# Attention probabilities: TensorE transposes replaced by VectorE 32×32 block transposes and a DRAM round trip, with new score, probability and output layouts

A Trainium2 kernel in Tile, reviewed for correctness before it was run.

## The reference

~~~python
import math
import jax, jax.numpy as jnp
from jax import lax
import numpy as np
D_MODEL = 1024
BATCH = 1
SEQ = 512
DEPTH = 1
HEAD_DIM = 64
N_ATT_HEADS = 12
ATT_WIDTH = N_ATT_HEADS * HEAD_DIM
DILATED_PATTERNS = ((128, 1), (512, 4), (2048, 16))
ATT_BLOCK = 128
SSM_EXPAND = 2
SSM_INNER = SSM_EXPAND * D_MODEL
SSM_HEAD_DIM = 64
SSM_HEADS = SSM_INNER // SSM_HEAD_DIM
SSM_GROUPS = 8
SSM_STATE = 128
SSM_CONV = 4
SSM_CHUNK = 128
CONV_DIM = SSM_INNER + 2 * SSM_GROUPS * SSM_STATE
FFN_HIDDEN = 4 * D_MODEL
N_BRANCHES = 2
IN_SPLITS = (ATT_WIDTH, ATT_WIDTH, ATT_WIDTH, SSM_INNER, CONV_DIM, SSM_HEADS, N_BRANCHES * D_MODEL)
IN_PROJ_WIDTH = sum(IN_SPLITS)
RMS_EPS = 1e-6
kernel_name = "hybrid_dilated_attn_mamba2_gated_block"
def rmsnorm(x, w):
    x32 = x.astype(jnp.float32)
    y = x32 * lax.rsqrt(jnp.mean(x32 * x32, axis=-1, keepdims=True) + RMS_EPS)
    return (y * w.astype(jnp.float32)).astype(x.dtype)
def alibi_slopes(n):
    def pow2(m):
        start = 2.0 ** (-8.0 / m)
        return [start ** (i + 1) for i in range(m)]
    if (n & (n - 1)) == 0:
        s = pow2(n)
    else:
        c = 2 ** int(math.floor(math.log2(n)))
        s = pow2(c) + pow2(2 * c)[0::2][: n - c]
    return jnp.asarray(np.array(s, dtype=np.float32))
def dilated_window_attention(q, k, v, slopes, window, dilation):
    b, s, h, dh = q.shape
    band = window // dilation
    blk = ATT_BLOCK
    span = dilation * blk
    s_pad = -(-s // span) * span
    pad = ((0, 0), (0, s_pad - s), (0, 0), (0, 0))
    q, k, v = [jnp.pad(t, pad) for t in (q, k, v)]
    nb = s_pad // span
    qb = q.reshape(b, nb, blk, dilation, h, dh)
    kb = k.reshape(b, nb, blk, dilation, h, dh)
    vb = v.reshape(b, nb, blk, dilation, h, dh)
    def with_prev(t):
        prev = jnp.concatenate([jnp.zeros_like(t[:, :1]), t[:, :-1]], axis=1)
        return jnp.concatenate([prev, t], axis=2)
    kk, vv = with_prev(kb), with_prev(vb)
    scores = jnp.einsum('bnirhd,bnjrhd->bnrhij', qb, kk,
                        preferred_element_type=jnp.float32) * (dh ** -0.5)
    i_idx = jnp.arange(blk)[:, None]
    j_idx = jnp.arange(2 * blk)[None, :]
    dist = blk + i_idx - j_idx
    n_idx = jnp.arange(nb)[:, None, None]
    valid = (dist >= 0) & (dist <= band) & ((n_idx > 0) | (j_idx >= blk))
    bias = -slopes[:, None, None] * (dist * dilation).astype(jnp.float32)
    scores = scores + bias[None, None, None]
    scores = jnp.where(valid[None, :, None, None], scores, -jnp.inf)
    m = jnp.max(scores, axis=-1, keepdims=True)
    p = jnp.exp(scores - m)
    l = jnp.sum(p, axis=-1)
    o = jnp.einsum('bnrhij,bnjrhd->bnirhd', p, vv.astype(jnp.float32))
    l_t = jnp.transpose(l, (0, 1, 4, 2, 3))
    m_t = jnp.transpose(m[..., 0], (0, 1, 4, 2, 3))
    o = o / l_t[..., None]
    o = o.reshape(b, s_pad, h, dh)[:, :s]
    return o, m_t.reshape(b, s_pad, h)[:, :s], l_t.reshape(b, s_pad, h)[:, :s]
def ssd_chunked(x, dt, a, bmat, cmat):
    b, s, g, hg, p = x.shape
    n = bmat.shape[-1]
    ch = SSM_CHUNK
    s_pad = -(-s // ch) * ch
    padlen = s_pad - s
    x = jnp.pad(x.astype(jnp.float32), ((0, 0), (0, padlen), (0, 0), (0, 0), (0, 0)))
    dt = jnp.pad(dt, ((0, 0), (0, padlen), (0, 0), (0, 0)))
    bmat = jnp.pad(bmat.astype(jnp.float32), ((0, 0), (0, padlen), (0, 0), (0, 0)))
    cmat = jnp.pad(cmat.astype(jnp.float32), ((0, 0), (0, padlen), (0, 0), (0, 0)))
    c = s_pad // ch
    xd = (x * dt[..., None]).reshape(b, c, ch, g, hg, p)
    la = jnp.moveaxis((dt * a).reshape(b, c, ch, g, hg), 2, -1)
    bc = bmat.reshape(b, c, ch, g, n)
    cc = cmat.reshape(b, c, ch, g, n)
    a_cs = jnp.cumsum(la, axis=-1)
    tril = jnp.tril(jnp.ones((ch, ch), dtype=bool))
    decay = jnp.exp(jnp.where(tril, a_cs[..., :, None] - a_cs[..., None, :], -jnp.inf))
    cb = jnp.einsum('bclgn,bcsgn->bcgls', cc, bc)
    y_diag = jnp.einsum('bcghls,bcsghp->bclghp', cb[:, :, :, None] * decay, xd)
    decay_states = jnp.exp(a_cs[..., -1:] - a_cs)
    states = jnp.einsum('bclgn,bcghl,bclghp->bcghpn', bc, decay_states, xd)
    chunk_decay = jnp.exp(a_cs[..., -1])
    def step(hstate, inp):
        st, dec = inp
        return hstate * dec[..., None, None] + st, hstate
    init = jnp.zeros((b, g, hg, p, n), jnp.float32)
    _, prev = lax.scan(step, init, (jnp.moveaxis(states, 1, 0), jnp.moveaxis(chunk_decay, 1, 0)))
    prev = jnp.moveaxis(prev, 0, 1)
    y_off = jnp.einsum('bclgn,bcghpn,bcghl->bclghp', cc, prev, jnp.exp(a_cs))
    return (y_diag + y_off).reshape(b, s_pad, g, hg, p)[:, :s]
def mamba2_mixer(z, xbc, dt_raw, conv_w, conv_b, dt_bias, a_log, d_skip, norm_w):
    b, s, _ = z.shape
    hg = SSM_HEADS // SSM_GROUPS
    xbc = lax.conv_general_dilated(xbc, conv_w[:, None, :], window_strides=(1,),
                                   padding=[(SSM_CONV - 1, 0)],
                                   dimension_numbers=('NWC', 'WIO', 'NWC'),
                                   feature_group_count=CONV_DIM) + conv_b
    xbc = jax.nn.silu(xbc)
    xs, bm, cm = jnp.split(xbc, [SSM_INNER, SSM_INNER + SSM_GROUPS * SSM_STATE], axis=-1)
    xh = xs.reshape(b, s, SSM_GROUPS, hg, SSM_HEAD_DIM)
    bm = bm.reshape(b, s, SSM_GROUPS, SSM_STATE)
    cm = cm.reshape(b, s, SSM_GROUPS, SSM_STATE)
    dt = jax.nn.softplus((dt_raw + dt_bias).astype(jnp.float32)).reshape(b, s, SSM_GROUPS, hg)
    a = -jnp.exp(a_log.astype(jnp.float32)).reshape(SSM_GROUPS, hg)
    y = ssd_chunked(xh, dt, a, bm, cm)
    y = y + d_skip.astype(jnp.float32).reshape(SSM_GROUPS, hg)[:, :, None] * xh.astype(jnp.float32)
    y = y.reshape(b, s, SSM_INNER) * jax.nn.silu(z.astype(jnp.float32))
    yg = y.reshape(b, s, SSM_GROUPS, SSM_INNER // SSM_GROUPS)
    yg = yg * lax.rsqrt(jnp.mean(yg * yg, axis=-1, keepdims=True) + RMS_EPS)
    y = yg.reshape(b, s, SSM_INNER) * norm_w.astype(jnp.float32)
    return y.astype(z.dtype)
def setup_inputs(seed: int = 0) -> dict:
    key = jax.random.key(seed)
    ks = jax.random.split(key, 20)
    f32 = jnp.float32
    def nrm(k, shape, scale):
        return jax.random.normal(k, shape, f32) * scale
    def gain(k, width):
        return 1.0 + 0.05 * jax.random.normal(k, (DEPTH, width), f32)
    dt0 = jnp.exp(jax.random.uniform(ks[7], (DEPTH, SSM_HEADS), f32,
                                     math.log(1e-3), math.log(1e-1)))
    return {
        "x": jax.random.normal(ks[0], (BATCH, SEQ, D_MODEL), f32),
        "norm_mix_pre_w": gain(ks[1], D_MODEL),
        "w_in": nrm(ks[2], (DEPTH, D_MODEL, IN_PROJ_WIDTH), D_MODEL ** -0.5),
        "b_gate": nrm(ks[3], (DEPTH, N_BRANCHES * D_MODEL), 0.02),
        "conv_w": nrm(ks[4], (DEPTH, SSM_CONV, CONV_DIM), SSM_CONV ** -0.5),
        "conv_b": nrm(ks[5], (DEPTH, CONV_DIM), 0.02),
        "dt_bias": dt0 + jnp.log(-jnp.expm1(-dt0)),
        "a_log": jnp.log(jax.random.uniform(ks[8], (DEPTH, SSM_HEADS), f32, 1.0, 16.0)),
        "d_skip": 1.0 + 0.1 * jax.random.normal(ks[9], (DEPTH, SSM_HEADS), f32),
        "ssm_norm_w": gain(ks[10], SSM_INNER),
        "w_att_proj": nrm(ks[11], (DEPTH, ATT_WIDTH, D_MODEL), ATT_WIDTH ** -0.5),
        "w_ssm_proj": nrm(ks[12], (DEPTH, SSM_INNER, D_MODEL), SSM_INNER ** -0.5),
        "w_out": nrm(ks[13], (DEPTH, D_MODEL, D_MODEL), D_MODEL ** -0.5),
        "norm_mix_post_w": gain(ks[14], D_MODEL),
        "norm_ffn_pre_w": gain(ks[15], D_MODEL),
        "w_up": nrm(ks[16], (DEPTH, D_MODEL, FFN_HIDDEN), D_MODEL ** -0.5),
        "w_down": nrm(ks[17], (DEPTH, FFN_HIDDEN, D_MODEL), FFN_HIDDEN ** -0.5),
        "norm_ffn_post_w": gain(ks[18], D_MODEL),
    }
def reference(x, norm_mix_pre_w, w_in, b_gate, conv_w, conv_b, dt_bias, a_log, d_skip,
              ssm_norm_w, w_att_proj, w_ssm_proj, w_out, norm_mix_post_w, norm_ffn_pre_w,
              w_up, w_down, norm_ffn_post_w):
    b, s, _ = x.shape
    slopes = alibi_slopes(N_ATT_HEADS)
    offsets = [int(o) for o in np.cumsum(IN_SPLITS)[:-1]]
    h = x
    for layer in range(DEPTH):
        u = rmsnorm(h, norm_mix_pre_w[layer])
        proj = u @ w_in[layer]
        q, k, v, z, xbc, dt_raw, gate_logits = jnp.split(proj, offsets, axis=-1)
        q = q.reshape(b, s, N_ATT_HEADS, HEAD_DIM)
        k = k.reshape(b, s, N_ATT_HEADS, HEAD_DIM)
        v = v.reshape(b, s, N_ATT_HEADS, HEAD_DIM)
        outs, maxes, dens = [], [], []
        for window, dilation in DILATED_PATTERNS:
            o_g, m_g, l_g = dilated_window_attention(q, k, v, slopes, window, dilation)
            outs.append(o_g)
            maxes.append(m_g)
            dens.append(l_g)
        m_all = jnp.stack(maxes)
        wts = jnp.exp(m_all - jnp.max(m_all, axis=0, keepdims=True)) * jnp.stack(dens)
        att = jnp.sum(wts[..., None] * jnp.stack(outs), axis=0) / jnp.sum(wts, axis=0)[..., None]
        att = att.reshape(b, s, ATT_WIDTH).astype(x.dtype) @ w_att_proj[layer]
        ssm = mamba2_mixer(z, xbc, dt_raw, conv_w[layer], conv_b[layer], dt_bias[layer],
                           a_log[layer], d_skip[layer], ssm_norm_w[layer])
        ssm = ssm @ w_ssm_proj[layer]
        gates = jax.nn.sigmoid(gate_logits + b_gate[layer])
        g_att, g_ssm = jnp.split(gates, 2, axis=-1)
        mixed = (g_att * att + g_ssm * ssm) @ w_out[layer]
        h = h + rmsnorm(mixed, norm_mix_post_w[layer])
        f = rmsnorm(h, norm_ffn_pre_w[layer])
        f = jnp.square(jax.nn.relu(f @ w_up[layer])) @ w_down[layer]
        h = h + rmsnorm(f, norm_ffn_post_w[layer])
    return h
_drawn_inputs = setup_inputs
def setup_inputs(seed=0):
    import zlib
    import numpy as np
    out = dict(_drawn_inputs(seed))
    spreads = {}
    factors = {'b_gate': 8.0, 'conv_b': 2.725}
    for name, (base, spread) in spreads.items():
        noise = np.random.default_rng([zlib.crc32(name.encode()), seed]).standard_normal(out[name].shape)
        drawn = base * np.exp(spread * noise) if base else spread * noise
        out[name] = __import__('jax').numpy.asarray(drawn.astype(out[name].dtype))
    for name, factor in factors.items():
        out[name] = (out[name] * factor).astype(out[name].dtype)
    return out
~~~

## The kernel before

This version passed the check below.

Parts that the change does not touch are left out, as marked.

~~~python
import math
from contextlib import ExitStack
import numpy as np
import concourse.bass as bass
import concourse.tile as tile
from concourse import mybir
from concourse._compat import with_exitstack
from concourse.masks import make_identity
F32 = mybir.dt.float32
F32R = mybir.dt.float32r
AF = mybir.ActivationFunctionType
ALU = mybir.AluOpType
PSUM = bass.MemoryType.PSUM
DRAM = bass.MemoryType.DRAM
P = 128
T = 512
NT = 4
D = 1024
KD = D // P
NH = 12
AW = 768
INNER = 2048
GROUPS = 8
HG = 4
SH = 32
FFN = 4096
KF = FFN // P
EPS = 1e-6
OFF_Q, OFF_K, OFF_V, OFF_Z, OFF_X = 0, AW, 2 * AW, 3 * AW, 3 * AW + INNER
OFF_B = OFF_X + INNER
OFF_C = OFF_B + GROUPS * P
OFF_DT = OFF_C + GROUPS * P
OFF_G = OFF_DT + SH
UC = 256
UF = KD * UC
HT = T // 2
WIN = range(4, FFN // UC)
BIG = 1e30
FILL0, FILL1, FILLA, FILLB, FILLC = 3.0, 4.0, 3.0, 2.8, 2.8
SSM_FILL = (2, 7, 4, 3, 10.5, 5, 4.5)
SSM_LAST = (3, 8, 4, 3, 9, 8, 8)
V_ORDER = tuple((d, i) for d in (1, 0, 2) for i in range(NT))
V_STEPS = {(1, 0, 2): (("s", 2),), (1, 0, 5): (("t", 1),), (1, 0, 6): (("n", 2),), (1, 1, 1): (("s", 3),),
           (1, 1, 3): (("t", 2),), (1, 1, 5): (("n", 3),), (1, 2, 3): (("t", 3), ("w", 0)), (1, 2, 7): (("p", 0),)}
WARM = 14
WARM_AT = {1: 3, 3: 2, 5: 2}
ATT_UNITS = ("q0", "k0", "ga0", "q1", "k1", "ga1", "q2", "k2", "ga2", "ga3", "gs0", "z0")
# ... lines 48 to 55 left out
SLOPES = [float(np.float32(s)) for s in _slopes(NH)]
# ... lines 57 to 66 left out
def hybrid_block(ctx: ExitStack, tc: tile.TileContext, a: dict):
# ... lines 68 to 71 left out
    const = ctx.enter_context(tc.tile_pool(name="const", bufs=1))
    wpool = ctx.enter_context(tc.tile_pool(name="wpool", bufs=2))
    dram = ctx.enter_context(tc.tile_pool(name="dram", bufs=1, space=DRAM))
    def split(src, hi, lo, eng=None, pinned=False, lo_pinned=False):
        ins = act.activation(hi, src, AF.Copy)
        if pinned:
# ... lines 78 to 85 left out
    def prep(i, offset=300, eng=None):
# ... lines 87 to 89 left out
        with tc.high_priority(offset=offset):
            stage = wpool.tile([P, UF], F32, name=f"ws_{key}", tag="ws", bufs=2)
# ... lines 92 to 99 left out
    def split_unit(key, stage, free, eng, offset, lo_pinned=False):
        with tc.high_priority(offset=offset):
            hi = wpool.tile([P, UF], F32R, name=f"wh_{key}", tag="wh", bufs=2)
            lo = wpool.tile([P, UF], F32R, name=f"wl_{key}", tag="wl", bufs=2)
# ... lines 104 to 138 left out
    for j in range(2):
        col_unit(f"ap{j}", w_att, j * UC, k=AW // P)
    for g in range(GROUPS):
        col_unit(f"x{g}", w_in, OFF_X + g * UC)
# ... lines 143 to 147 left out
        if g == 0:
            for j in (2, 3):
                col_unit(f"ap{j}", w_att, j * UC, k=AW // P)
        else:
            col_unit(f"z{g}", w_in, OFF_Z + g * UC)
# ... lines 153 to 162 left out
    ident = const.tile([P, P], F32, name="ident")
    make_identity(nc, ident)
    mhalf = const.tile([P, 1], F32, name="mhalf")
    pool.memset(mhalf, -0.5)
    def load_const(name, shape, src, at=const):
        t = at.tile(shape, F32, name=name)
        sp.dma_start(t, src)
        return t
    def rstd_of(dst, ms, ms2=None):
        if ms2 is None:
            dve.tensor_scalar(dst, ms, EPS, None, ALU.add)
        else:
            dve.tensor_scalar(dst, ms, ms2, EPS, ALU.add, ALU.add)
        pool.tensor_tensor(dst, dst, mhalf.broadcast_to(list(dst.shape)), op=ALU.pow)
    ones = const.tile([P, P], F32, name="ones")
    pool.memset(ones, 1.0)
    RD = 1.0 / math.sqrt(D)
    def pin(ins):
        return tc.keep_in_program_order(ins)
    def mm(*args, **kw):
        tc.keep_in_program_order(pe.matmul(*args, **kw))
    def tr(dst, src):
        tc.keep_in_program_order(pe.transpose(dst, src, ident))
    def cost(n):
        return 3 * max(n, 256) / 2400.0
    def three(ps, wh, wl, uh, ul, start, stop, w_moving=False):
        if w_moving:
            mm(ps, uh, wh, start=start, stop=False)
            mm(ps, uh, wl, start=False, stop=False)
            mm(ps, ul, wh, start=False, stop=stop)
        else:
            mm(ps, wh, uh, start=start, stop=False)
            mm(ps, wh, ul, start=False, stop=False)
            mm(ps, wl, uh, start=False, stop=stop)
    heap = ExitStack()
    hp = heap.enter_context(tc.tile_pool(name="heap", bufs=12, side="right", reuse_waits="tile"))
    def hbuf(name, dt=F32, tag="hA"):
        return hp.tile([P, T], dt, name=name, tag=tag)
    ps_ctx = ExitStack()
    psg = ps_ctx.enter_context(tc.tile_pool(name="psg", bufs=3, space=PSUM, reuse_waits="tile"))
    psa = ps_ctx.enter_context(tc.tile_pool(name="psa", bufs=5, space=PSUM, reuse_waits="tile"))
    def gbank(name):
        return psg.tile([P, T], F32, name=name, tag="g")
    def abank(name):
        return psa.tile([P, T], F32, name=name, tag="a")
    uctx = ExitStack()
    up_ = uctx.enter_context(tc.tile_pool(name="upool", bufs=1, side="right", reuse_waits="tile"))
    uh = up_.tile([P, KD, T], F32R, name="uh")
    ul = up_.tile([P, KD, T], F32R, name="ul")
    vpool = ExitStack()
    vp = vpool.enter_context(tc.tile_pool(name="vpool", bufs=1, side="right", reuse_waits="tile"))
    vtok = vp.tile([P, NT, AW], F32, name="vtok")
    GC = GROUPS * NT * HG
    dtp = const.tile([P, GROUPS, NT, HG], F32, name="dtp")
    ds_ = const.tile([P, GC], F32, name="ds")
    cd = const.tile([P, GC], F32, name="cd")
    acs = const.tile([P, GC], F32, name="acs")
    acs_d = dram.tile([P, P], F32, name="acs_d")
    with tc.tile_pool(name="start", bufs=1, reuse_waits="tile") as st:
        VW = UC + SH
        row0 = st.tile([P, D], F32, name="row0")
        ncol = st.tile([P, KD], F32, name="ncol")
        xt = st.tile([P, NT, D], F32, name="xt")
        ws0 = st.tile([P, KD, VW], F32, name="ws_v0")
        wh0 = st.tile([P, KD, VW], F32R, name="wh_v0")
        wl0 = st.tile([P, KD, VW], F32R, name="wl_v0")
        raw = st.tile([P, NT, SH], F32, name="dtraw")
        rows = st.tile([P, 2, SH], F32, name="rows")
        def load_x(i):
            for cs in (slice(0, T), slice(T, D)) if i < 2 else (slice(0, D),):
                sp.dma_start(xt[:, i, cs], a["x"][0, i * P : (i + 1) * P, cs])
        def load_row(cs):
            sp.dma_start(row0[:, cs], a["norm_mix_pre_w"][:, cs].broadcast_to([P, T]))
        load_x(0)
        ws1, wh1, wl1 = [wpool.tile([P, UF], dt, name=f"{n}_v1", tag=n, bufs=2)
                         for n, dt in (("ws", F32), ("wh", F32R), ("wl", F32R))]
        act.dma_start(ncol, a["norm_mix_pre_c"])
        for k in range(0, KD, 2):
            sp.dma_start(v3(ws1, KD)[:, k : k + 2, :], w_in[:, k : k + 2, OFF_V + UC : OFF_V + 2 * UC])
            if k == 2:
                load_x(1)
        load_row(slice(0, T))
        load_row(slice(T, D))
        for i in range(2, NT):
            load_x(i)
        sp.dma_start(ws0[:, :, :UC], w_in[:, :, OFF_V : OFF_V + UC])
        sp.dma_start(ws0[:, :, UC:], w_in[:, :, OFF_DT : OFF_DT + SH])
        ssq = st.tile([P, NT], F32, name="ssq")
        sq0 = st.tile([P, 2, 2], F32, name="sq0")
        rs = st.tile([P, NT], F32, name="rs")
        uns, pts = {}, {}
        def square_u(i):
            un = uns[i] = st.tile([P, D], F32, name=f"un{i}", tag="un", bufs=2)
# ... lines 256 to 260 left out
            else:
                pin(act.activation(un, xt[:, i, :], AF.Square, scale=RD, accum_out=ssq[:, i : i + 1]))
                pin(dve.tensor_scalar(rs[:, i : i + 1], ssq[:, i : i + 1], EPS, None, ALU.add))
            pin(pool.tensor_tensor(rs[:, i : i + 1], rs[:, i : i + 1], mhalf, op=ALU.pow))
        def norm_u(i, parts=(0, 1)):
            for b in parts:
                cs = slice(b * T, (b + 1) * T)
                if i == 0:
                    pin(dve.tensor_scalar(uns[i][:, cs], xt[:, i, cs], rs[:, i : i + 1], None, ALU.mult))
# ... lines 270 to 272 left out
        def transpose_u(i, b, banks=1):
            pt = [abank(f"ut{i}_{b}{n}") for n in range(banks)]
            for j in range(4):
                k = 4 * b + j
                tr(pt[j % banks][:, j * P : (j + 1) * P], uns[i][:, k * P : (k + 1) * P])
            pts[i, b] = pt[0]
            for j in range(4):
                pts[4 * b + j] = pt[j % banks][:, j * P : (j + 1) * P]
        def split_u0(k):
            hi = uh[:, k, 0:P]
            pin(act.activation(hi, pts[k], AF.Copy, scale=ncol[:, k : k + 1]))
            pin(dve.scalar_tensor_tensor(ul[:, k, 0:P], pts[k], ncol[:, k : k + 1], hi.bitcast(F32), op0=ALU.mult,
                                         op1=ALU.subtract))
        def split_u(i, b):
            p3 = pts.pop((i, b)).rearrange("p (k t) -> p k t", k=4)
            hi = uh[:, 4 * b : 4 * b + 4, i * P : (i + 1) * P]
            pin(act.activation(hi, p3, AF.Copy))
            pin(dve.tensor_tensor(ul[:, 4 * b : 4 * b + 4, i * P : (i + 1) * P], p3, hi.bitcast(F32), op=ALU.subtract))
        def split_v1(k, eng=dve):
            ks = slice(k * UC, (k + 2) * UC)
            pin(act.activation(wh1[:, ks], ws1[:, ks], AF.Copy))
            pin(eng.tensor_tensor(wl1[:, ks], ws1[:, ks], wh1[:, ks].bitcast(F32), op=ALU.subtract))
        def split_v0(k, eng=dve):
            ks = slice(k, k + 4)
            pin(act.activation(wh0[:, ks, :], ws0[:, ks, :], AF.Copy))
            pin(eng.tensor_tensor(wl0[:, ks, :], ws0[:, ks, :], wh0[:, ks, :].bitcast(F32), op=ALU.subtract))
        warm = gbank("warm")
        def warm_up(n):
            for _ in range(n):
                mm(warm[:, 0:P], ones, ones, start=True, stop=True)
        warm_up(WARM)
        square_u(0)
# ... lines 305 to 309 left out
        split_u0(1)
        split_v1(2, pool)
        split_u0(2)
        split_u0(3)
# ... lines 314 to 321 left out
        norm_u(1, (1,))
        for j, n in enumerate(("dt_bias", "a_log")):
            sp.dma_start(rows[:, j, :], a[n].broadcast_to([P, SH]))
        dist = load_const("dist", [P, T], a["dist"], vp)
# ... lines 326 to 332 left out
        def values(d, i):
            isl = slice(i * P, (i + 1) * P)
            n = VW if d == 0 else UC
            hi, lo = (wh0, wl0) if d == 0 else wv[d]
            ps = gbank(f"psv{d}_{i}")
            for k in range(KD):
                three(ps[:, :n], hi[:, k, :], lo[:, k, :], uh[:, k, isl], ul[:, k, isl],
                      k == 0, k == KD - 1, w_moving=True)
                yield
            act.activation(vtok[:, i, d * UC : (d + 1) * UC], ps[:, :UC], AF.Copy)
            if d == 0:
                dve.tensor_tensor(raw[:, i, :], ps[:, UC:VW], rows[:, 0, :], op=ALU.add)
        wv = {1: (v3(wh1, KD), v3(wl1, KD))}
        for d, i in V_ORDER:
            for k, _ in enumerate(values(d, i)):
                if (d, i) == (1, 0):
                    warm_up(WARM_AT.get(k, 0))
                for step, n in V_STEPS.get((d, i, k), ()):
# ... lines 351 to 355 left out
                    elif step == "w":
                        split_v0(0)
                        split_v0(4, pool)
                    elif step == "p":
                        prep(0, 0)
# ... lines 361 to 363 left out
        for t in (cw, cb_, bg):
            pool.tensor_scalar(t, t, 0.5, None, ALU.mult)
        prep(1)
        prep(2)
        t = [vp.tile([P, GROUPS, NT, HG], F32, name=f"dt{j}") for j in range(4)]
# ... lines 369 to 388 left out
    dtc = dtp.rearrange("p g c h -> p (g c h)")
    def gemm_part(ps, hi3, lo3, c, ks, k_n, rh, rl, n0=0, n1=T):
        for k in ks:
            three(ps[:, n0:n1], hi3[:, k, c * P : (c + 1) * P], lo3[:, k, c * P : (c + 1) * P],
                  rh(k)[:, n0:n1], rl(k)[:, n0:n1], k == 0, k == k_n - 1)
            yield cost(n1 - n0)
    def gemm_ch(ps, hi3, lo3, c, k_n, rh, rl, n0=0, n1=T):
        for _ in gemm_part(ps, hi3, lo3, c, range(k_n), k_n, rh, rl, n0, n1):
            pass
    class Filler:
# ... lines 399 to 403 left out
        def run(self, us):
            self.spent += us
            while self.tasks and self.spent > 0:
                try:
                    self.spent -= next(self.tasks[0][1])
                except StopIteration:
                    self.tasks.pop(0)
        def through(self, name):
            while any(n == name for n, _ in self.tasks):
                for _ in self.tasks[0][1]:
                    pass
                self.tasks.pop(0)
            self.spent = 0.0
    fill = Filler()
    uhk, ulk = (lambda k: uh[:, k, :]), (lambda k: ul[:, k, :])
    att = [(hbuf(f"ah{p}", F32R), hbuf(f"al{p}", F32R)) for p in range(NH // 2)]
    SOFF = {3: 0, 2: 512, 0: 896, 1: 1024}
    POFF = {0: 0, 1: 512, 3: 896, 2: 1024}
    BANKS = ((0, 512), (512, 1024), (1024, 1280))
    actx = ExitStack()
    ap = actx.enter_context(tc.tile_pool(name="attn", bufs=2, side="right", reuse_waits="tile"))
    gates = {}
    def in_unit(key, evac):
        hi, lo = take(key)
        for c in range(2):
            ps = gbank(f"ps{key}_{c}")
            yield from gemm_part(ps, v3(hi, KD), v3(lo, KD), c, range(KD), KD, uhk, ulk)
            with tc.high_priority(offset=400):
                evac(c, ps)
        done()
    def gate_unit(n, j):
        def evac(c, ps):
            o = 2 * j + c
            b = o if n == "ga" else KD + o
            gates[n, o] = hbuf(f"{n}t{o}", tag="hB")
            act.activation(gates[n, o], ps, AF.Tanh, bias=bg[:, b : b + 1], scale=0.5)
            if n == "gs" and j > 0:
                before_last(o)
        return in_unit(f"{n}{j}", evac)
# ... lines 443 to 449 left out
    def qk_tile(n, h):
        return ap.tile([P, T], F32R, name=f"{n}{h}", tag="qk", bufs=13)
    qs, kh, kl = {}, {}, {}
    def qk_unit(n, d):
        def evac(c, ps):
            for half in range(2):
                own = slice(64 * half, 64 * half + 64)
                oth = slice(64 - 64 * half, 128 - 64 * half)
                h = 4 * d + 2 * c + half
                if n == "q":
                    t = qs[h] = qk_tile("qs", h)
                    act.activation(t[own, :], ps[own, :], AF.Copy, scale=-0.125)
                    dve.scalar_tensor_tensor(t[oth, :], ps[own, :], -0.125, t[own, :].bitcast(F32),
                                             op0=ALU.mult, op1=ALU.subtract)
                else:
                    t, tl = kh[h], kl[h] = qk_tile("kh", h), qk_tile("kl", h)
                    act.activation(t[own, :], ps[own, :], AF.Copy)
                    act.activation(t[oth, :], ps[own, :], AF.Copy)
                    for r in (own, oth):
                        dve.tensor_tensor(tl[r, :], ps[own, :], t[own, :].bitcast(F32), op=ALU.subtract)
        return in_unit(f"{n}{d}", evac)
    probs, pT, outs = {}, {}, {}
    def head_scores(h):
        strip = ap.tile([P, T], F32, name=f"strip{h}", tag="strip", bufs=2)
        pool.tensor_scalar(strip, dist, SLOPES[h], None, ALU.mult)
        pool.tensor_tensor(strip, strip, mask, op=ALU.add)
        s = probs[h] = ap.tile([P, 1280], F32, name=f"s{h}", tag="s", bufs=2)
        st = ap.tile([P, 3, NT], F32, name=f"st{h}", tag="st", bufs=2)
        for grp in ((3,), (2, 0), (1,)):
            pq = abank(f"pq{h}_{grp[0]}")
            base = SOFF[grp[0]]
            for i in grp:
                n = (i + 1) * P
                o = SOFF[i] - base
                isl = slice(i * P, (i + 1) * P)
                mm(pq[:, o : o + n], qs[h][:, isl], kh[h][:, 0:n], start=True, stop=False)
                mm(pq[:, o : o + n], qs[h][:, isl], kl[h][:, 0:n], start=False, stop=True)
            for i in grp:
                n = (i + 1) * P
                o = SOFF[i] - base
                sv = s[:, SOFF[i] : SOFF[i] + n]
                dve.tensor_tensor_reduce(sv, pq[:, o : o + n], strip[:, T - n : T], 1.0, 3e38,
                                         ALU.add, ALU.min, st[:, 0, i : i + 1])
                act.activation(sv, sv, AF.Exp, bias=st[:, 0, i : i + 1], scale=-1.0,
                               accum_out=st[:, 1, i : i + 1])
        dve.reciprocal(st[:, 2, :], st[:, 1, :])
        for i in range(NT):
            sv = s[:, SOFF[i] : SOFF[i] + (i + 1) * P]
            dve.tensor_scalar(sv, sv, st[:, 2, i : i + 1], None, ALU.mult)
    def head_transpose(h):
        s = probs.pop(h)
        pT[h] = ap.tile([P, 1280], F32, name=f"pT{h}", tag="pT", bufs=3)
        for b, grp in enumerate(((0,), (1, 3), (2,))):
            b0, b1 = BANKS[b]
            pt = abank(f"pt{h}_{b}")
            for j in grp:
                for i in range(j, NT):
                    c = POFF[j] - b0 + (i - j) * P
                    tr(pt[:, c : c + P], s[:, SOFF[i] + j * P : SOFF[i] + (j + 1) * P])
            act.activation(pT[h][:, b0:b1], pt[:, : b1 - b0], AF.Copy)
    def pair_values(p):
        po = abank(f"po{p}")
        for j in (0, 1, 3, 2):
            n = T - j * P
            for half in range(2):
                h = 2 * p + half
                mm(po[64 * half : 64 * half + 64, j * P : T], vtok[:, j, h * 64 : (h + 1) * 64],
                   pT[h][:, POFF[j] : POFF[j] + n], start=j == 0, stop=j == 2)
        split(po, att[p][0], att[p][1])
    sz0 = []
    for key in ATT_UNITS:
        n, j = key[:-1], int(key[-1])
        fill.add(key, qk_unit(n, j) if n in "qk" else z_unit(0, sz0) if n == "z" else gate_unit(n, j))
    fill.through("q0")
    pc, pa, pt = abank("pc"), abank("pa"), abank("pact")
    mm(pc[:, 0:GC], tri, la, start=True, stop=True)
    mm(pa[:, 0:GC], ones, la, start=True, stop=True)
    dve.tensor_copy(acs, pc[:, 0:GC])
    dve.tensor_tensor(ds_, pa[:, 0:GC], acs, op=ALU.subtract)
    act.activation(ds_, ds_, AF.Exp)
    act.activation(cd, pa[:, 0:GC], AF.Exp)
    fill.run(5.0)
    tr(pt[:, 0:GC], acs)
    acsT = vp.tile([P, P], F32, name="acsT")
    dve.tensor_copy(acsT, pt[:, 0:GC])
    pool.dma_start(acs_d, acsT)
    fill.through("k0")
    fill.run(FILL0)
    head_scores(0)
    fill.run(FILL1)
    for h in range(NH):
        if h + 1 < NH:
            if (h + 1) % 4 == 0:
                fill.through(f"k{(h + 1) // 4}")
            head_scores(h + 1)
        fill.run(FILLA)
        head_transpose(h)
        if h % 2 == 0 and h > 0:
            fill.run(FILLB)
            pair_values(h // 2 - 1)
            fill.run(FILLC)
        else:
            fill.run(FILLB + FILLC)
    fill.through("z0")
    mixa = [gates["ga", o] for o in range(KD)]
    def att_unit(j):
        hi, lo = take(f"ap{j}")
        w = v3(hi[:, : 6 * UC], 6), v3(lo[:, : 6 * UC], 6)
        pss = [gbank(f"psap{2 * j + c}") for c in range(2)]
        for c, ks in ((0, range(5)), (1, range(5)), (0, (5,)), (1, (5,))) if j == 0 else ((0, range(6)), (1, range(6))):
            yield from gemm_part(pss[c], *w, c, ks, 6, lambda k: att[k][0], lambda k: att[k][1])
            if ks[-1] == 5:
                o = 2 * j + c
                dve.scalar_tensor_tensor(mixa[o], mixa[o], 1.0, pss[c], op0=ALU.add, op1=ALU.mult)
            if j == 0 and c == 0 and ks[0] == 0:
                pair_values(NH // 2 - 1)
        done()
    for j in range(2):
# ... lines 568 to 572 left out
    sg = sctx.enter_context(tc.tile_pool(name="ssm", bufs=1, side="right", reuse_waits="tile"))
    acc = [None] * KD
    def conv_silu(ct, ps, tag, bufs):
        h = sg.tile([P, T], F32, name=f"ch{ct}", tag="ch", bufs=2)
# ... lines 577 to 580 left out
        t = sg.tile([P, T], F32, name=f"ct{ct}", tag=tag, bufs=bufs)
# ... lines 582 to 590 left out
    def project_unit(g, evac):
        hi, lo = take(f"sp{g}")
        h3, l3 = v3(hi, 2), v3(lo, 2)
        yt = yts.pop(g)
        for o in range(KD):
            ps = gbank(f"pssp{g}_{o}")
            yield from gemm_part(ps, h3, l3, o, range(2), 2, lambda k: yt[0][:, k, :], lambda k: yt[1][:, k, :])
            with tc.high_priority(offset=400):
                later = evac(o, ps)
            if later:
                with tc.high_priority(offset=200):
                    later()
        done()
    def acc_evac(g):
        def evac(o, ps):
            if g == 0:
                acc[o] = hbuf(f"acc{o}")
                act.activation(acc[o], ps, AF.Copy)
            else:
                dve.tensor_tensor(acc[o], acc[o], ps, op=ALU.add)
# ... lines 611 to 620 left out
    TC = T - P
    ws_e = {}
    def decays(g):
        w = sg.tile([P, 16, P], F32, name=f"w{g}", tag="w")
        pool.dma_start(w, acs_d[16 * g : 16 * g + 16, :].rearrange("(o r) l -> o r l", o=1).broadcast_to([P, 16, P]))
        e = sg.tile([P, 2, TC], F32, name=f"e{g}", tag="e")
        w5 = w.rearrange("p (c j f) l -> p f j c l", c=NT, j=2)
        for half in range(2):
            rs_ = slice(64 * half, 64 * half + 64)
            for j in range(2):
                pin(act.activation(e[rs_, j, :].rearrange("p (c l) -> p c l", c=3), w5[rs_, half, j, 1:, :], AF.Exp))
        for r in range(16):
            pin(act.activation(w[:, r, :], w[:, r, :], AF.Relu, scale=-1.0, bias=acs[:, g * 16 + r : g * 16 + r + 1]))
        pin(act.activation(w, w, AF.Exp, scale=-1.0))
        ws_e[g] = w, e
    def ssm_group(g, sz):
        xs2 = [convs.pop((g, c)) for c in range(2)]
        w, e = ws_e.pop(g)
        xd = sg.tile([P, NT * UC], F32, name=f"xd{g}", tag="xd")
        for b in range(2):
            pt = abank(f"ptx{g}_{b}")
            for c2 in range(2):
                c = 2 * b + c2
                for j, xx in enumerate(xs2):
                    tr(pt[:, c2 * UC + j * P : c2 * UC + (j + 1) * P], xx[:, c * P : (c + 1) * P])
            dve.tensor_tensor(h64(xd[:, b * T : (b + 1) * T]), h64(pt), bc64(dtc, g, 2 * b, 2 * b + 2), op=ALU.mult)
        xs = sg.tile([P, 3 * UC], F32, name=f"xs{g}", tag="prev")
        dve.tensor_tensor(h64(xs), h64(xd[:, : 3 * UC]), bc64(ds_, g, 0, 3), op=ALU.mult)
        xsp = [sg.tile([P, 3 * UC], F32R, name=f"xs{n}{g}", tag=f"xs{n}") for n in "hl"]
        split(xs, *xsp)
        yield
        bt, ct = convs.pop((g, 2)), convs.pop((g, 3))
        pb = abank(f"pb{g}")
        for c in range(3):
            tr(pb[:, c * P : (c + 1) * P], bt[:, c * P : (c + 1) * P])
        bk = [sg.tile([P, TC], F32R, name=f"bk{n}{g}", tag=f"bk{n}") for n in "hl"]
        split(pb[:, :TC], *bk)
        pcb = abank(f"pcb{g}")
        for c in range(NT):
            cs = slice(c * P, (c + 1) * P)
            mm(pcb[:, cs], bt[:, cs], ct[:, cs], start=True, stop=True)
        cbm = sg.tile([P, NT, P], F32, name=f"cbm{g}", tag="cbm")
        dve.tensor_tensor(cbm, pcb.rearrange("p (c l) -> p c l", c=NT), tri.unsqueeze(1).broadcast_to([P, NT, P]),
# ... lines 664 to 668 left out
        prev = sg.tile([P, 3, UC], F32, name=f"prev{g}", tag="prev")
        pst = [abank(f"pst{g}_{b}") for b in range(2)]
        for c in range(3):
            pv = pst[c // 2][:, (c % 2) * UC : (c % 2 + 1) * UC]
            bs, us = slice(c * P, (c + 1) * P), slice(c * UC, (c + 1) * UC)
            three(pv, bk[0][:, bs], bk[1][:, bs], xsp[0][:, us], xsp[1][:, us], True, True)
        with tc.high_priority(offset=200):
            act.activation(prev[:, 0, :], pst[0][:, 0:UC], AF.Copy)
            for c in (1, 2):
                pv = pst[c // 2][:, (c % 2) * UC : (c % 2 + 1) * UC]
                pin(dve.tensor_tensor(h64(prev[:, c, :]), h64(prev[:, c - 1, :]), bc64(cd, g, c, c + 1), op=ALU.mult))
                pin(dve.tensor_tensor(prev[:, c, :], prev[:, c, :], pv, op=ALU.add))
        while held:
            held.pop()()
        yield
        ys, sq = [], []
        pyds = [abank(f"pyd{g}_{j}") for j in range(2)]
        for j in range(2):
            for c in range(NT):
                for half in range(2):
                    h = 2 * j + half
                    mm(pyds[j][64 * half : 64 * half + 64, c * P : (c + 1) * P],
                       xd[:, c * UC + h * 64 : c * UC + (h + 1) * 64], w[:, c * HG + h, :], start=True, stop=True)
        for j in range(2):
            y = sg.tile([P, T], F32, name=f"y{g}_{j}", tag="y", bufs=2)
            dve.scalar_tensor_tensor(y, xs2[j], dskip[:, 2 * g + j : 2 * g + j + 1], pyds[j], op0=ALU.mult, op1=ALU.add)
            pyo = abank(f"pyo{g}_{j}")
            for c in range(1, NT):
                mm(pyo[:, (c - 1) * P : c * P], prev[:, c - 1, j * P : (j + 1) * P], ct[:, c * P : (c + 1) * P],
                   start=True, stop=True)
            t1 = sg.tile([P, TC], F32, name=f"t1{g}_{j}", tag="t1", bufs=2)
# ... lines 700 to 702 left out
            q = sg.tile([P, T], F32, name=f"sq{g}_{j}", tag="sq", bufs=2)
# ... lines 704 to 708 left out
        yield
        pn = abank(f"pn{g}")
        for c in range(NT):
            mm(pn[32 * c : 32 * c + 32, :P], ones[:, :32], sq[0][:, c * P : (c + 1) * P], start=True, stop=True)
        pnt = sg.tile([P, 4, 32], F32, name=f"pnt{g}", tag="pnt")
        dve.transpose(pnt.rearrange("p b q -> p (b q)"), pn[:, :P])
        rt = sg.tile([P, NT], F32, name=f"rt{g}", tag="rt", bufs=2)
        rstd_of(rt, pnt[:, :, 0])
        row = dram.tile([P, NT], F32, name=f"rt_d{g}")
        pool.dma_start(row, rt)
        rstd = sg.tile([P, T], F32, name=f"rg{g}", tag="rg")
        pool.dma_start(rstd, row.rearrange("(o t) c -> o (t c)", o=1).broadcast_to([P, T]))
        if g + 1 < GROUPS:
            decays(g + 1)
        yield
        yield
        yt = yts[g] = [sg.tile([P, 2, T], F32R, name=f"yt{n}{g}", tag=f"yt{n}", bufs=1) for n in "hl"]
        for j in range(2):
            pin(dve.scalar_tensor_tensor(ys[j], ys[j], nw[:, 2 * g + j : 2 * g + j + 1], rstd,
                                         op0=ALU.mult, op1=ALU.mult))
            split(ys[j], yt[0][:, j, :], yt[1][:, j, :])
    def before_last(o):
        dve.scalar_tensor_tensor(acc[o], gates["gs", o], 1.0, acc[o], op0=ALU.add, op1=ALU.mult)
# ... lines 732 to 737 left out
    for g in range(GROUPS):
        fill.add(f"x{g}", x_unit(g))
        fill.add(f"bc{g}", bc_unit(g))
        if g == 0:
            for j in (2, 3):
                fill.add(f"ap{j}", att_unit(j))
        else:
            fill.add(f"z{g}", z_unit(g, szs[g]))
# ... lines 746 to 750 left out
    for g in range(GROUPS):
        steps = ssm_group(g, szs[g])
        fill.through(f"bc{g}")
        for n, us in enumerate(SSM_LAST if g == GROUPS - 1 else SSM_FILL):
            fill.run(us)
            if n == 3 and g > 0:
                fill.through(f"z{g}")
            next(steps, None)
    fill.through("gs3")
    mix = []
    def merge(o, ps):
        gt = gates["gs", o]
        dve.scalar_tensor_tensor(gt, gt, 1.0, ps, op0=ALU.add, op1=ALU.mult)
        def rest():
            dve.tensor_tensor(acc[o], acc[o], gt, op=ALU.add)
            mh, ml = hbuf(f"mh{o}", F32R), hbuf(f"ml{o}", F32R, "hB")
            pin(act.activation(mh, acc[o], AF.Copy, scale=0.5))
            dve.scalar_tensor_tensor(ml, acc[o], 0.5, mh.bitcast(F32), op0=ALU.mult, op1=ALU.subtract)
            mix.append((mh, ml))
# ... lines 770 to 775 left out
    ow = octx.enter_context(tc.tile_pool(name="outw", bufs=1, side="right", reuse_waits="tile"))
    w23 = []
    for j in range(2):
        with tc.high_priority():
            stage = wpool.tile([P, UF], F32, name=f"ws_o{2 + j}", tag="ws", bufs=2)
            sp.dma_start(v3(stage, 4), w_out[:, 4 * j : 4 * j + 4, T:D])
        hi = ow.tile([P, UF], F32R, name=f"wh_o{2 + j}", tag=f"oh{j}")
        lo = ow.tile([P, UF], F32R, name=f"wl_o{2 + j}", tag=f"ol{j}")
        split(stage, hi, lo, pinned=True)
        w23.append((hi, lo))
    rp = ctx.enter_context(tc.tile_pool(name="resid", bufs=1, reuse_waits="tile"))
    hres = rp.tile([P, NT, D], F32, name="hres")
    for i in range(NT):
        sp.dma_start(hres[:, i, :], a["x"][0, i * P : (i + 1) * P, :])
    rowp = ow.tile([P, D], F32, name="rowp", tag="rowp")
    sp.dma_start(rowp, a["norm_mix_post_w"].broadcast_to([P, D]))
    rowf = ow.tile([P, D], F32, name="rowf", tag="rowf")
    sp.dma_start(rowf, a["norm_ffn_pre_w"].broadcast_to([P, D]))
    sm = rp.tile([P, 6, NT], F32, name="sm")
    rp.tile([P, 104], F32, name="gap")
    fctx = ExitStack()
    fp = fctx.enter_context(tc.tile_pool(name="fpool", bufs=1, reuse_waits="tile"))
    fh = fp.tile([P, KD, T], F32R, name="fh")
    fl = fp.tile([P, KD, T], F32R, name="fl")
    def add_normed(i, pss, row, dst, at, parts=((0, T), (T, D))):
        ts_ = []
        for b in range(2):
            cs = slice(b * T, (b + 1) * T)
            jk = rp.tile([P, T], F32, name=f"jk{at}{i}_{b}", tag="jk", bufs=1)
            act.activation(jk, pss[b], AF.Square, scale=RD, accum_out=sm[:, at + b, i : i + 1])
            if b == 1:
                rstd_of(sm[:, at, i : i + 1], sm[:, at, i : i + 1], sm[:, at + 1, i : i + 1])
            t = rp.tile([P, T], F32, name=f"t{at}{i}_{b}", tag="jf", bufs=2)
            dve.tensor_tensor(t, pss[b], row[:, cs], op=ALU.mult)
            ts_.append(t)
        for c0, c1 in parts:
            tv = ts_[c0 // T][:, c0 % T : c0 % T + c1 - c0]
            dve.scalar_tensor_tensor(dst[:, c0:c1], tv, sm[:, at, i : i + 1], hres[:, i, c0:c1],
                                     op0=ALU.mult, op1=ALU.add)
    def out_part(ps, i, j, w, ks=range(4)):
        for k in ks:
            o = 4 * j + k
            three(ps, v3(w[0], 4)[:, k, :], v3(w[1], 4)[:, k, :], mix[o][0][:, i * P : (i + 1) * P],
                  mix[o][1][:, i * P : (i + 1) * P], o == 0, o == KD - 1, w_moving=True)
    left = [abank(f"pso{i}") for i in range(NT)]
    right = [None] * NT
    for j in range(2):
# ... lines 823 to 834 left out
    def f_norm(i):
        fn[i] = ow.tile([P, D], F32, name=f"fn{i}", tag="un", bufs=2)
# ... lines 837 to 850 left out
    pss = [None] * 4
    def up_first(k, n0, n1):
        if n0 == 0:
            pss[k] = abank(f"psu{k}") if k == 3 else gbank(f"psu{k}")
# ... lines 855 to 880 left out
    hidp = ctx.enter_context(tc.tile_pool(name="hid", bufs=1, side="right", reuse_waits="tile"))
    hid = hidp.tile([P, KF, T], F32, name="hidden")
    def hidden(k, ps):
        r = rp.tile([P, T], F32, name=f"r{k}", tag="jf", bufs=2)
# ... lines 885 to 887 left out
    wp = wctx.enter_context(tc.tile_pool(name="win", bufs=1, reuse_waits="tile"))
    sm_ = {n: [wp.tile([P, KD // 2, HT], F32R, name=f"{n}{e}") for e in "hl"] for n in ("S1", "S2", "S4")}
    tt = wp.tile([P, 4, T], F32, name="tt")
# ... lines 891 to 895 left out
    A = {f"A{t + 1}{k + 1}": [blk(fh, t, k), blk(fl, t, k)] for t, k in ((0, 0), (0, 1), (1, 1))} | sm_
# ... lines 897 to 920 left out
    ps8 = ctx.enter_context(tc.tile_pool(name="ps8", bufs=8, space=PSUM, reuse_waits="tile"))
    ub = lambda k: ps8.tile([P, T], F32, name=f"psu{k}", tag="b")
    stages = {}
    def load_up(j):
        if j < WIN[0] or j not in WIN:
            return
        with tc.high_priority(offset=300):
            stages[j] = wpool.tile([P, UF], F32, name=f"ws_up{j}", tag="ws", bufs=2)
# ... lines 929 to 946 left out
    def new_parts(w, e):
        w.extend(wpool.tile([P, UF], F32R, name=f"{n}_win{e}", tag=n, bufs=2) for n in ("wh", "wl"))
    PLACE = {"B11": (wa, 0), "B21": (wa, 1), "T1": (wa, 2), "T2": (wa, 3), "T3": (wb, 0), "T4": (wb, 1)}
    def quarter(n, j):
        t, q = PLACE[n] if n != "B22" else (wb, 2 + j % 2)
        return [v3(x[:, q * T : (q + 1) * T], 4) for x in t]
    def split_w(dst, src):
        hi, lo = dst
        pin(act.activation(hi, src, AF.Copy))
# ... lines 956 to 985 left out
    def out_c(j, n, t):
        return hid[:, 2 * j + n, HT * t : HT * t + HT]
    def relu(x, src=None):
        with tc.high_priority(offset=0 if src is None else 400):
            pin(act.activation(x, x if src is None else src, AF.Relu))
# ... lines 991 to 993 left out
    def copy(j, b):
        us[j, b] = wp.tile([P, HT], F32, name=f"us{b}{j}", tag=f"us{b}", bufs=1)
# ... lines 996 to 1009 left out
    for j in WIN:
# ... lines 1011 to 1052 left out
        if j == last - 3:
            hs0 = [rp.tile([P, T], F32R, name=f"h{e}0", tag="jf", bufs=2) for e in "hl"]
# ... lines 1055 to 1072 left out
    dctx = ctx.enter_context(tc.tile_pool(name="down", bufs=1, reuse_waits="tile"))
    wh_l = dctx.tile([P, UF], F32R, name="wh_l")
    wl_l = dctx.tile([P, UF], F32R, name="wl_l")
    hsp = ctx.enter_context(tc.tile_pool(name="hsplit", bufs=4, reuse_waits="tile"))
    rowe = dctx.tile([P, D], F32, name="rowe")
    pool.dma_start(rowe, a["norm_ffn_post_w"].broadcast_to([P, D]))
    pso = [[ps8.tile([P, T], F32, name=f"psd{i}_{b}", tag="b") for b in range(2)] for i in range(NT)]
    def hsplit(k, tp=hsp, tag="h", n=4):
        hh = tp.tile([P, T], F32R, name=f"hh{k}", tag=tag + "h", bufs=n)
        hl = tp.tile([P, T], F32R, name=f"hl{k}", tag=tag + "l", bufs=n)
# ... lines 1083 to 1092 left out
    def last_parts():
        with tc.high_priority(offset=300):
            stage = wpool.tile([P, UF], F32, name="ws_l", tag="ws", bufs=2)
# ... lines 1096 to 1110 left out
    for i in range(NT):
# ... lines 1112 to 1114 left out
        ot = dctx.tile([P, D], F32, name=f"ot{i}", tag="ot", bufs=2)
# ... lines 1116 to 1119 left out
_INS = ["x", "norm_mix_pre_w", "w_in", "b_gate", "conv_w", "conv_b", "dt_bias", "a_log", "d_skip",
        "ssm_norm_w", "w_att_proj", "w_ssm_proj", "w_out", "norm_mix_post_w", "norm_ffn_pre_w",
        "w_up", "w_down", "norm_ffn_post_w"]
_OUTS = [((1, 512, 1024), "float32")]
def kernel(**inputs):
# ... lines 1125 to 1139 left out
    for name, v in data.items():
        v = _np.ascontiguousarray(v)
        arrays[f"in_{name}_dram"] = v
        args[name] = nc.dram_tensor(f"in_{name}_dram", v.shape, _mybir.dt.from_np(v.dtype), kind="ExternalInput").ap()
    for i, (shape, dtype) in enumerate(_OUTS):
        args["out"] = nc.dram_tensor(f"out_{i}_dram", shape, _mybir.dt.from_np(_np.dtype(dtype)), kind="ExternalOutput").ap()
# ... lines 1146 to 1150 left out
~~~

## The change

The change takes the per-head probability transposes off TensorE and out of PSUM. VectorE transposes 32×32 blocks of the normalised scores into one zeroed staging tile. GpSimd-queue DMAs then put the blocks in key-row order in DRAM and load them back as `pT`. Queries stay in a 32-interleaved order through the value matmul, and the hi/lo split of the result restores token order. Strips are built one head ahead, and the values of pairs 0–4 are computed one head earlier.

~~~diff
--- before.py
+++ after.py
@@ -416,11 +416,10 @@
             self.spent = 0.0
     fill = Filler()
     uhk, ulk = (lambda k: uh[:, k, :]), (lambda k: ul[:, k, :])
     att = [(hbuf(f"ah{p}", F32R), hbuf(f"al{p}", F32R)) for p in range(NH // 2)]
-    SOFF = {3: 0, 2: 512, 0: 896, 1: 1024}
-    POFF = {0: 0, 1: 512, 3: 896, 2: 1024}
-    BANKS = ((0, 512), (512, 1024), (1024, 1280))
+    SOFF = {1: 0, 0: 256, 2: 384, 3: 768}
+    POFF = {0: 0, 1: 512, 2: 896, 3: 1152}
     actx = ExitStack()
     ap = actx.enter_context(tc.tile_pool(name="attn", bufs=2, side="right", reuse_waits="tile"))
     gates = {}
     def in_unit(key, evac):
@@ -467,27 +466,34 @@
                     act.activation(t[oth, :], ps[own, :], AF.Copy)
                     for r in (own, oth):
                         dve.tensor_tensor(tl[r, :], ps[own, :], t[own, :].bitcast(F32), op=ALU.subtract)
         return in_unit(f"{n}{d}", evac)
-    probs, pT, outs = {}, {}, {}
-    def head_scores(h):
-        strip = ap.tile([P, T], F32, name=f"strip{h}", tag="strip", bufs=2)
+    pT = {}
+    sqt = ap.tile([P, 1536], F32, name="sqt", tag="sqt", bufs=1)
+    pool.memset(sqt, 0.0)
+    strips = {}
+    def make_strip(h):
+        strip = strips[h] = ap.tile([P, T], F32, name=f"strip{h}", tag="strip", bufs=2)
         pool.tensor_scalar(strip, dist, SLOPES[h], None, ALU.mult)
         pool.tensor_tensor(strip, strip, mask, op=ALU.add)
-        s = probs[h] = ap.tile([P, 1280], F32, name=f"s{h}", tag="s", bufs=2)
+    make_strip(0)
+    def head_scores(h):
+        strip = strips.pop(h)
+        if h + 1 < NH:
+            make_strip(h + 1)
+        s = ap.tile([P, 1280], F32, name=f"s{h}", tag="s", bufs=1)
         st = ap.tile([P, 3, NT], F32, name=f"st{h}", tag="st", bufs=2)
         for grp in ((3,), (2, 0), (1,)):
             pq = abank(f"pq{h}_{grp[0]}")
-            base = SOFF[grp[0]]
             for i in grp:
                 n = (i + 1) * P
-                o = SOFF[i] - base
+                o = 3 * P if i == 0 else 0
                 isl = slice(i * P, (i + 1) * P)
                 mm(pq[:, o : o + n], qs[h][:, isl], kh[h][:, 0:n], start=True, stop=False)
                 mm(pq[:, o : o + n], qs[h][:, isl], kl[h][:, 0:n], start=False, stop=True)
             for i in grp:
                 n = (i + 1) * P
-                o = SOFF[i] - base
+                o = 3 * P if i == 0 else 0
                 sv = s[:, SOFF[i] : SOFF[i] + n]
                 dve.tensor_tensor_reduce(sv, pq[:, o : o + n], strip[:, T - n : T], 1.0, 3e38,
                                          ALU.add, ALU.min, st[:, 0, i : i + 1])
                 act.activation(sv, sv, AF.Exp, bias=st[:, 0, i : i + 1], scale=-1.0,
@@ -495,28 +501,46 @@
         dve.reciprocal(st[:, 2, :], st[:, 1, :])
         for i in range(NT):
             sv = s[:, SOFF[i] : SOFF[i] + (i + 1) * P]
             dve.tensor_scalar(sv, sv, st[:, 2, i : i + 1], None, ALU.mult)
-    def head_transpose(h):
-        s = probs.pop(h)
+        head_transpose(h, s)
+    def head_transpose(h, s):
+        for n0, tiles, kt in ((SOFF[0], 1, 0), (SOFF[1], 3, 0), (SOFF[1], 3, 1), (SOFF[2], 2, 2), (SOFF[3], 1, 3)):
+            first = 0 if n0 == SOFF[0] else 4 - tiles
+            src = s[:, n0 + kt * P : n0 + kt * P + (tiles - 1) * 3 * P + P]
+            if tiles > 1:
+                src = bass.AP(tensor=src.tensor, offset=src.offset,
+                              ap=[src.ap[0], [3 * P, tiles], [32, 4], [1, 32]])
+            else:
+                src = src.rearrange("p (q c j) -> p q c j", q=1, j=32)
+            w = P if kt < 2 else 64
+            dst = sqt[:, 1024 * (kt // 2) + 4 * w * (kt % 2) : 1024 * (kt // 2) + 4 * w * (kt % 2) + 4 * w]
+            q0 = first if kt < 2 else first - 2
+            dst = dst.rearrange("p (c q j) -> p q c j", c=4, j=32)[:, q0 : q0 + tiles]
+            dve.transpose(dst, src)
+        rows_ = [dram.tile([2 * P, 4 * w], F32, name=f"p_d{h}_{w}") for w in (P, 64)]
+        for b, w in enumerate((P, 64)):
+            for r in range(4):
+                rs_ = slice(32 * r, 32 * r + 32)
+                pool.dma_start(rows_[b][:, r * w : (r + 1) * w].rearrange("(m i) x -> i m x", i=32),
+                               sqt[rs_, 1024 * b : 1024 * b + 8 * w].rearrange("i (m x) -> i m x", x=w))
         pT[h] = ap.tile([P, 1280], F32, name=f"pT{h}", tag="pT", bufs=3)
-        for b, grp in enumerate(((0,), (1, 3), (2,))):
-            b0, b1 = BANKS[b]
-            pt = abank(f"pt{h}_{b}")
-            for j in grp:
-                for i in range(j, NT):
-                    c = POFF[j] - b0 + (i - j) * P
-                    tr(pt[:, c : c + P], s[:, SOFF[i] + j * P : SOFF[i] + (j + 1) * P])
-            act.activation(pT[h][:, b0:b1], pt[:, : b1 - b0], AF.Copy)
+        for kt in range(4):
+            n = 4 - kt
+            src = rows_[kt // 2][(kt % 2) * P : (kt % 2) * P + P, :].rearrange("p (r x) -> p r x", r=4)
+            pool.dma_start(pT[h][:, POFF[kt] : POFF[kt] + n * P].rearrange("p (r x) -> p r x", r=4),
+                           src[:, :, 32 * (kt % 2) :])
     def pair_values(p):
         po = abank(f"po{p}")
+        pov = po.rearrange("p (r x) -> p r x", r=4)
         for j in (0, 1, 3, 2):
             n = T - j * P
             for half in range(2):
                 h = 2 * p + half
-                mm(po[64 * half : 64 * half + 64, j * P : T], vtok[:, j, h * 64 : (h + 1) * 64],
-                   pT[h][:, POFF[j] : POFF[j] + n], start=j == 0, stop=j == 2)
-        split(po, att[p][0], att[p][1])
+                mm(pov[64 * half : 64 * half + 64, :, 32 * j :], vtok[:, j, h * 64 : (h + 1) * 64],
+                   pT[h][:, POFF[j] : POFF[j] + n].rearrange("p (r x) -> p r x", r=4), start=j == 0, stop=j == 2)
+        split(po.rearrange("p (r q j) -> p q r j", r=4, q=4), *(t.rearrange("p (q r j) -> p q r j", r=4, q=4)
+                                                                for t in att[p]))
     sz0 = []
     for key in ATT_UNITS:
         n, j = key[:-1], int(key[-1])
         fill.add(key, qk_unit(n, j) if n in "qk" else z_unit(0, sz0) if n == "z" else gate_unit(n, j))
@@ -542,12 +566,11 @@
             if (h + 1) % 4 == 0:
                 fill.through(f"k{(h + 1) // 4}")
             head_scores(h + 1)
         fill.run(FILLA)
-        head_transpose(h)
-        if h % 2 == 0 and h > 0:
+        if h % 2 == 1 and h < NH - 1:
             fill.run(FILLB)
-            pair_values(h // 2 - 1)
+            pair_values(h // 2)
             fill.run(FILLC)
         else:
             fill.run(FILLB + FILLC)
     fill.through("z0")
~~~

## The check

The check is the build for the chip, then a run in the instruction-level simulator with its race detector on. The run must end, and the outputs must be finite and agree with the reference within bounds. The ways it can end:

A. it passes
B. a data race: two accesses to the same memory (SBUF, PSUM or DRAM) that nothing orders, a PSUM bank conflict among them
C. a semaphore race: a wait that different increments can meet, or an increment or clear that is not ordered with a wait and can change what the wait sees
D. deadlock or hang: instructions wait on each other for ever, whether the build finds the cycle, the simulator stops, or the run times out
E. NaN or inf turns up in an output or on the way
F. wrong values: finite, but they differ from the reference by more than the check allows
G. a read of memory that was never written or still holds another tile's data, or an access out of bounds
H. the build refuses the kernel: no space, an operand or instruction that the hardware rules do not allow, or a check of the builder such as low-precision accumulation
I. the chip stops the program with an error

## The review, before the run

**Score layout.** `SOFF = {1: 0, 0: 256, 2: 384, 3: 768}` fills 1280 columns exactly. Key tile 0 of queries 1, 2, 3 sits at 0, 384, 768. Key tile 1 sits at 128, 512, 896. Key tile 2 of queries 2, 3 sits at 640, 1024, and (3,3) at 1152. The step `3 * P` in the hand-built AP is right each time, and its last element stays inside the row. PSUM offsets `o` are 0 for tiles 1, 2, 3 and 384 for tile 0, the same as before.

**Block transpose.** The Trainium skill's VectorE page says the engine transposes each 32×32 block independently. So `sqt[32r+a]`, at (kt, c, q, b), holds the probability of query 128q+32r+b for key 128kt+32c+a. Destination ranges are 0–512, 512–1024, 1024–1280 and 1280–1536. `q0` gives 0, 1, 1, 0, 1 over the five calls. Query slot 0 of kt 1 and of kt 3 is never written by a transpose, but `pool.memset(sqt, 0.0)` covers it.

**DRAM round trip.** A write puts `sqt[32r+i, m*w+x]` at row 32m+i, column r*w+x. With m = 4(kt%2)+c, the row is the key within its pair of key tiles. The eight writes cover both [256,512] and [256,256] completely, so nothing unwritten is read. The reads take x from `32 * (kt % 2)`, giving widths 128, 96, 64, 32. These equal `n * P / 4`, and `POFF` ends at 1280. The `p_d{h}_{w}` names are distinct, and heads do not share DRAM tiles.

**Values.** `pov[..., :, 32 * j :]` is [64, 4, 128-32j], matching the rearranged `pT`. The j=0 matmul starts all 512 columns of its two quadrants, and later ones accumulate onto subsets. The two halves use different quadrants, so neither start clears the other. The split reads (r q j) as (q r j) and writes index 128q+32r+j, which is token order. Three free dims are within the three-dimensional tensor_tensor patterns.

**Ordering and slots.**
- `s` has one slot. `head_transpose(h, s)` runs inside `head_scores(h)`, so every reader of `s` precedes the next head's first write.
- `sqt` is one tile. The next head's transposes wait on the eight DMA reads through Tile's dependencies.
- `pT` has three slots. `pair_values(0)` is emitted after head 2 and before head 3 needs a slot, and `pair_values(1)` after head 4 and before head 5. Pairs 0–4 run at h = 1, 3, 5, 7, 9, and pair 5 in `att_unit`.
- `strip` has two slots. Strip h+1 replaces strip h-1, whose reads were emitted in the previous call.
- On pinned TensorE order, `pair_values(0)` waits for head 1's DMAs. That chain depends on no later matmul, so no cycle forms.
- PSUM pressure falls: three `pq` banks plus one `po` against five.

**Space.** One `s` buffer (5120 B) goes and `sqt` (6144 B) arrives, a net +1024 B per partition.
- `attn` becomes 26624 + 4096 + 5120 + 15360 + 6144 plus the small `st`, about 57.5 KB. The closed `start` pool used about 57.2–57.6 KB over the same base.
- The base is about 151 KiB: wpool 48, heap 48, u 32, an estimated 18.5 of vpool and 4.6 of const. The total is then about 207 KiB. The Trainium skill's SBUF page puts usable space near 208 KiB, so it fits narrowly. Some const and vpool tiles are not shown.

**Numerics.** A block transpose and DMA copies move fp32 bits unchanged. Normalisation still precedes the transpose, and the final matmul order is unchanged.

**Least trust.** `dve.transpose(dst, src)` on a four-dimensional pattern with a raw `bass.AP` source is the weakest place. The kernel's other visible use is two-dimensional. The shapes agree, [P, tiles, 4, 32] on both sides. The AP keeps `src.tensor` and `src.offset`, so dependency tracking by tensor should still see `s`. A builder restriction on dims is the main remaining danger, followed by the narrow SBUF margin.

Chances: A 74%, B 4%, C 1%, D 4%, E 1%, F 4%, G 2%, H 9%, I 1%.

Forecast: A

## The result

The version passed the check. It also gave the right result on a Trainium2 chip.

## Why

The change moves data through four layouts, so the result rests on the permutations undoing one another. `SOFF = {1: 0, 0: 256, 2: 384, 3: 768}` places query tiles 1, 2 and 3 so that one key tile recurs every 384 columns. Key tile 1 of query tiles 1, 2 and 3 sits at 128, 512 and 896. The step `[3 * P, tiles]` therefore hits each one, and its last element stays inside the 1280-column row.

Source and destination of `dve.transpose(dst, src)` are both walked as (q, c, j). Each 32×32 block is transposed and keeps its position in that sequence. `sqt` then holds, on partition 32r+a, the probability of query 128q+32r+b for key 32c+a of the key tile.

The write with `"(m i) x -> i m x"` rebuilds full key rows, because row 32m+i with m = 4(kt%2)+c is key 128(kt%2)+32c+i. The regrouping of rows is done on the DRAM side; on the SBUF side the partition stays the leading dim. The read starts at `32 * (kt % 2)`, so the four key tiles give 128, 96, 64 and 32 columns per r, which is `n * P / 4`.

The value matmul keeps the order (r, q, b), with `pov[64 * half : 64 * half + 64, :, 32 * j :]` as its output. The final split reads `(r q j)` and writes `(q r j)`, which is token order. Leaving `po` unpermuted in that split would have kept every value finite and put tokens in the wrong columns (not run).

The whole-tile DMAs also read staging columns that no transpose writes: query slot 0 of key tiles 1 and 3. `pool.memset(sqt, 0.0)` writes them. They travel to DRAM, and the shifted read skips them. Without the memset the DMA would read memory that this tile never wrote (not run).

Reuse is ordered by position in the code and by Tile's dependencies. `s` has one slot, and `head_transpose(h, s)` stands inside `head_scores(h)`, before the next head first writes `s`. `sqt` is a single tile, so the next head's transposes must follow the eight DMAs that read it. The DRAM rows are named per head and width, and heads do not share them. Their only hazard is read after write, between the eight stores and the four loads on the GpSimd queue.

`pT` has three slots. Head 2 is written in the trip h = 1, and `pair_values(0)` follows in that same trip. Head 3 comes in the next trip, after that pair's reads. Pair 5 is left to `att_unit`, which is why the condition has `h < NH - 1`. On TensorE, pair 0 waits for DMAs that depend on no later matmul, so that wait is not circular.

In PSUM, the j = 0 matmul of each half starts all 512 columns of its own 64 partitions. Later matmuls add to subsets of those columns. The two halves lie in different quadrants, so neither start clears the other's bits.

The passing build shows that the four-dimensional transpose with a raw `bass.AP` is accepted and that the pools fit. It does not show how much SBUF is left. The waits that Tile emitted are not printed, and no run with a part left out is shown. The necessity of the memset or of any one wait is therefore read from the code, not measured.

## On a chip

On a chip the stores to `rows_` must have landed before the loads into `pT` begin, and the Trainium skill's page "DMA: Bandwidth & Descriptors" says that a shared queue does not order two DMAs and that the full completion semaphore does. The check's race detector covers DRAM and reported nothing, and the run on a Trainium2 chip gave the right result. Both agree with such waits being present, though the waits are not printed and how often the chip run was made is not shown.

## The review in hindsight

The forecast was right. The deciding step was working the layout through to the end: "The split reads (r q j) as (q r j) and writes index 128q+32r+j, which is token order." Together with the column counts 128, 96, 64, 32, that was the main argument against the wrong-values case. The note that query slot 0 of key tiles 1 and 3 is covered by the memset was the argument against the unwritten-read case.

There is one real gap. Under ordering, the review treats `s`, `sqt`, `pT` and `strip`, but for the DRAM rows it says only that names are distinct and coverage is complete. It never says what orders the stores before the loads, although that is the one new read-after-write through DRAM. The answer lies in Tile's tracking of `dram.tile` accesses.

The SBUF total of about 207 KiB was an estimate over partly unseen pools. The build confirmed that it fits but not the figure.

## What to carry to other kernels

When a transpose is replaced by block transposes and DMAs, write the index held at each stage in terms of token and key, and follow it to the consumer that restores the order. Look for columns that a whole-tile DMA reads but no producer writes, and find the line that fills them. For a DRAM round trip, find what orders the load after the store, since sharing a queue does not. Then count slots in code order, because moving a consumer one trip earlier can change which tiles are live together.
